# A change to a kernel

A Trainium2 kernel in Tile. Each change is traced through the code before it is run; then its result is given, and at the end why.

## The inputs

From the reference program:

~~~python
D_MODEL = 1024
BATCH = 1
SEQ = 512
DEPTH = 2
PLE_DIM = 256
Q_BLOCK = 128
RNN_WIDTH = 512
RNN_BLOCKS = 8
CONV_WIDTH = 4
LRU_C = 8.0
DSA_HEADS = 8
DSA_HEAD_DIM = 64
IDX_HEADS = 4
IDX_DIM = 64
DSA_TOPK_MAX = 256
MLA_HEADS = 16
MLA_Q_LORA = 512
MLA_KV_LORA = 256
MLA_NOPE = 64
MLA_ROPE = 32
MLA_V = 64
ROPE_BASE = 10000.0
D_FF = 4 * D_MODEL
DN_ALPHA = (2 * DEPTH) ** 0.25
DN_BETA = (8 * DEPTH) ** -0.25
LN_EPS = 1e-5
RMS_EPS = 1e-6
N_EVEN = (DEPTH + 1) // 2
N_ODD = DEPTH // 2
EVEN_SPLITS = (RNN_WIDTH, RNN_WIDTH, DSA_HEADS * DSA_HEAD_DIM, DSA_HEAD_DIM, DSA_HEAD_DIM,
               IDX_HEADS * IDX_DIM, IDX_DIM, IDX_HEADS)
EVEN_IN = sum(EVEN_SPLITS)
EVEN_MIX = RNN_WIDTH + DSA_HEADS * DSA_HEAD_DIM
MLA_DOWN = MLA_Q_LORA + MLA_KV_LORA + MLA_ROPE
MLA_MIX = MLA_HEADS * MLA_V
CTX_LEN = 256
GRID_W = 64
BLOCK = 128
WINDOW = 128
EPS = 1e-6
N_MOD = 6
D_FF_2 = 4 * D_MODEL
A_HEADS = 4
A_HEAD_DIM = D_MODEL // 8
A_WIDTH = A_HEADS * A_HEAD_DIM
B_HEADS = 8
def setup_inputs(seed=0):
    out = dict(first_inputs(seed))
    for name, value in second_inputs(seed + 1).items():
        if name != "x":
            out[name + "_2"] = value
    return out
def setup_inputs(seed=0):
    import zlib
    import numpy as np
    out = dict(_drawn_inputs(seed))
    spreads = {}
    factors = {'hy_conv_b': 6.707,
     'hy_ga_b': 8.0,
     'hy_gx_b': 8.0,
     'mla_q_norm': 8.0,
     'mla_kv_norm': 8.0,
     'norm1_g_2': 3.348,
     'mlstm_norm_g_2': 8.0,
     'swa_q_norm_g_2': 8.0,
     'swa_k_norm_g_2': 8.0,
     'swa_sink_2': 8.0,
     'c_q_norm_g_2': 8.0,
     'c_k_norm_g_2': 8.0}
    for name, (base, spread) in spreads.items():
        noise = np.random.default_rng([zlib.crc32(name.encode()), seed]).standard_normal(out[name].shape)
        drawn = base * np.exp(spread * noise) if base else spread * noise
        out[name] = __import__('jax').numpy.asarray(drawn.astype(out[name].dtype))
    for name, factor in factors.items():
        out[name] = (out[name] * factor).astype(out[name].dtype)
    return out
~~~

## The kernel

This version passes the check below. Parts that the changes do not touch are left out, as marked.

~~~python
import math
from contextlib import ExitStack, contextmanager
import concourse.bass as bass
import concourse.tile as tile
from concourse import mybir
from concourse._compat import with_exitstack
F32 = mybir.dt.float32
F32R = mybir.dt.float32r
BF = mybir.dt.bfloat16
AF = mybir.ActivationFunctionType
ALU = mybir.AluOpType
PSUM = bass.MemoryType.PSUM
P = 128
D = 1024
S = 512
NT = 4
# ... lines 17 to 21 left out
class Net:
    def __init__(self, ctx, tc, a):
        self.tc, self.nc, self.a = tc, tc.nc, a
# ... lines 25 to 36 stand in the diff
    def const(self, shape, dt=F32, name="c"):
        return self.cp.tile(shape, dt, name=self.nm(name))
    def raw(self, shape):
        return self.rawp.tile(shape, F32, tag="raw", name=self.nm("raw"))
    def wt(self, shape):
        return self.wtp.tile(shape, F32R, tag="wt", name=self.nm("wt"))
    def xrow(self):
        return self.xp.tile([P, D], F32, tag="x", name=self.nm("x"))
    def act(self, shape, dt=F32R):
        return self.actp.tile(list(shape), dt, tag="act", name=self.nm("act"))
    def sm(self, shape, dt=F32, tag="s", bufs=8):
        return self.smp.tile(list(shape), dt, tag=tag, name=self.nm("sm"), bufs=bufs)
    def ps(self, tag, shape=(P, 512)):
        pool, bufs = self.pst[tag]
        return pool.tile(list(shape), F32, tag=tag, name=self.nm(tag), bufs=bufs)
    @contextmanager
    def psum(self, **bufs):
        old = dict(self.pst)
        with self.tc.tile_pool(name=self.nm("ps"), bufs=1, space=PSUM) as p:
# ... lines 56 to 64 stand in the diff
    def split(self, hi, lo, src, scale=None):
        nc = self.nc
        if scale is None:
            nc.scalar.copy(hi, src)
            nc.vector.tensor_tensor(lo, src, hi.bitcast(F32), op=ALU.subtract)
# ... lines 70 to 85 stand in the diff
            self.nc.tensor.matmul(ps, lhsT=l, rhs=r, start=(i == 0), stop=(i == len(seq) - 1))
    def kview(self, w):
        return w.rearrange("(k p) n -> p k n", p=P)
    def bcast(self, t, vec):
        self.nc.sync.dma_start(t, bass.AP(tensor=vec.tensor, offset=vec.offset, ap=[[0, P], [1, vec.shape[0]]]))
        return t
    def new_xT(self, T=S, nk=8):
        return [[self.act([P, 4, T]) for _ in range(nk // 4)] for _ in range(2)]
    def xk(self, xT, k):
        return xT[0][k // 4][:, k % 4, :], xT[1][k // 4][:, k % 4, :]
    def to_T(self, row, xT, t, nk=8, c0=0):
        nc = self.nc
        for g in range(nk // 4):
            ps = self.ps("tp", [P, 4, P])
# ... lines 100 to 107 left out
    def layer_norm(self, row, g, b):
        nc = self.nc
        st = self.sm([P, 2, 6], tag="st", bufs=4)
# ... lines 111 to 114 left out
        rs = self.sm([P, 1])
        self.rsqrt(rs, mv[:, 1:2], 1.0, 1e-5)
# ... lines 117 to 143 stand in the diff
        nh = DFF // 512
        def up(c):
            hid = [self.act([P, 4, T]) for _ in range(2)]
            def ev(base):
                def f(i, ps):
                    r = tmp("r", [P, T], 2)
                    nc.scalar.activation(r, ps, AF.Relu)
                    nc.scalar.activation(hid[0][:, base + i, :], r, AF.Square)
                    q = tmp("q", [P, T], 2)
                    nc.vector.tensor_tensor(q, r, r, op=ALU.mult)
                    nc.vector.tensor_tensor(hid[1][:, base + i, :], q, hid[0][:, base + i, :].bitcast(F32), op=ALU.subtract)
                return f
            for s in range(2):
                c0 = c * 512 + s * 256
                self.lin_fm([w1v[:, :, c0:c0 + 256]], xT, T, ev(2 * s))
# ... lines 159 to 169 stand in the diff
            hid = up(c)
            if prev is not None:
                down(c - 1, prev)
            prev = hid
# ... lines 174 to 182 stand in the diff
    def setup(self):
        nc, a = self.nc, self.a
        self.ident = self.const([P, P], name="ident")
        nc.sync.dma_start(self.ident, a["c_ident"])
# ... lines 187 to 191 left out
        nc.vector.tensor_copy(self.identb, self.ident)
        nc.vector.tensor_copy(self.trib, self.tri)
# ... lines 194 to 199 stand in the diff
            rows.append(r)
        for i in range(2):
            xT = self.new_xT()
            for t in range(NT):
                self.to_T(rows[t], xT, t)
            if i == 0:
                mixT = self.hybrid(xT)
                w_out = a["hy_w_out"][0]
            else:
                mixT = self.mla(xT)
                w_out = a["mla_w_out"][0]
            with self.scope("post") as tmp:
                self.post(i, rows, mixT, w_out, tmp)
        return rows
# ... lines 214 to 220 stand in the diff
            nc.vector.scalar_tensor_tensor(z, z, ALPHA, ps, op0=ALU.mult, op1=ALU.add)
            if h == 1:
                self.layer_norm(rows[t], g1, b1)
                self.to_T(rows[t], hT, t)
        self.lin_tm(w_out, mixT, NT, ev)
        def evg(h, t, ps):
# ... lines 227 to 233 stand in the diff
        g2, b2 = (self.bcast(tmp(n[-1], [P, D]), a[n][i]) for n in ("ln2_g", "ln2_b"))
        def acc(h, t, ps, c):
            z = rows[t][:, h * 512:(h + 1) * 512]
            nc.vector.tensor_tensor(z, z, ps, op=ALU.add)
# ... lines 238 to 262 stand in the diff
        w = lambda c0, c1: wv[:, :, c0:c1]
        mixT = [[None, None], [None, None]]
        with self.scope("hy") as base:
            kk = base("kk")
            v = base("v", [P, NT, 64])
            iw = base("iw", [P, NT, 4])
            with self.scope("idx") as tmp:
# ... lines 270 to 272 left out
                def ev(i, ps):
                    nc.scalar.copy(ikk[0:64, :], ps[0:64])
                    nc.vector.tensor_copy(ikk[64:128, :], ps[0:64])
                    nc.scalar.copy(iwT, ps[64:68])
                self.lin_fm([w(1920, 1988)], xT, S, ev, tiles=[(0, 68)])
                pw = self.ps("tp", [P, NT, 4])
# ... lines 279 to 285 left out
                def ev(i, ps):
                    nc.scalar.copy(kk[0:64, :], ps[0:64])
                    nc.vector.tensor_copy(kk[64:128, :], ps[0:64])
                    nc.scalar.copy(vT, ps[64:128])
                self.lin_fm([w(1536, 1664)], xT, S, ev)
                pv = self.ps("tp", [P, NT, 64])
# ... lines 292 to 309 left out
    def select(self, t, iq, ikk, iw, base, tmp):
        nc = self.nc
        W = (t + 1) * P
        sc = tmp("sc", bufs=2)[:, :W]
        for h in range(4):
# ... lines 315 to 318 left out
            if h == 0:
                nc.vector.tensor_scalar(sc, ps[:, :W], 0.0, iw[:, t, 0:1], op0=ALU.max, op1=ALU.mult)
            else:
                r = tmp("r")
# ... lines 323 to 328 stand in the diff
            nc.vector.match_replace(sc, m8, sc, SENT)
        d = self.dm(t, base)
        nc.vector.tensor_scalar(sc, sc, 0.5 * SENT, BIG, op0=ALU.is_gt, op1=ALU.mult)
        nc.vector.tensor_tensor(d[:, :W], d[:, :W], sc, op=ALU.add)
# ... lines 333 to 339 left out
    def dsa(self, t, q, kk, v, d, mixT, tmp):
        nc = self.nc
        W = (t + 1) * P
        pt = [tmp(f"pt{e}", [P, NT, 4, P]) for e in range(2)]
        for h in range(8):
# ... lines 345 to 349 left out
            nc.scalar.activation(dh[:, :W], d[:, :W], AF.Copy, scale=2.0 ** -(h + 1))
            mn = self.sm([P, 1])
            nl = tmp("nl", bufs=3)
            nc.vector.tensor_tensor_reduce(out=nl[:, :W], in0=ps[:, :W], in1=dh[:, :W], scale=1.0, scalar=3e38,
                                           op0=ALU.add, op1=ALU.min, accum_out=mn)
            self.softmax_neg(nl[:, :W], nl[:, :W], mn)
            pp = self.ps("tp", [P, NT, P])
# ... lines 357 to 362 stand in the diff
                nc.tensor.matmul(po[par * 64:par * 64 + 64], lhsT=v[:, kb, :], rhs=pt[par][:, kb],
                                 start=(kb == 0), stop=(kb == t))
        sl = slice(t * P, (t + 1) * P)
        self.split(mixT[0][1][:, :, sl], mixT[1][1][:, :, sl], po)
    def rg_lru(self, w, xT, mixT, tmp):
        nc, a = self.nc, self.a
        pr = tmp("pr", [32, P])
# ... lines 370 to 372 left out
        pp = self.ps("tp", [P, 32])
# ... lines 374 to 390 left out
        for c in range(2):
            def ev(i, ps):
                f = 2 * c + i
                xr, y = un[:, f, :], xc[:, f, :]
                nc.scalar.copy(xr, ps)
                nc.vector.tensor_scalar(y, xr, pm[:, 12 + f:13 + f], pm[:, 16 + f:17 + f], op0=ALU.mult, op1=ALU.add)
                for j in range(3):
                    d = 3 - j
                    nc.vector.scalar_tensor_tensor(y[:, d:], xr[:, :S - d], pm[:, 4 * j + f:4 * j + f + 1], y[:, d:],
                                                   op0=ALU.mult, op1=ALU.add)
            self.lin_fm([w(c * 256, c * 256 + 256)], xT, S, ev)
        for f in range(4):
            pa, px = self.ps("mm"), self.ps("mm")
            nc.tensor.matmul(pa, lhsT=bd[0][:, f, :], rhs=xc[:, f, :], start=True, stop=True)
            nc.tensor.matmul(px, lhsT=bd[1][:, f, :], rhs=xc[:, f, :], start=True, stop=True)
            r, t, q = tmp("r"), tmp("t"), tmp("q")
            nc.scalar.activation(r, pa, AF.Tanh, scale=0.5, bias=hb[:, f:f + 1])
# ... lines 408 to 413 stand in the diff
            nc.vector.scalar_tensor_tensor(xc[:, f, :], r, 1.0, xc[:, f, :], op0=ALU.add, op1=ALU.mult)
        for f in range(4):
            nc.scalar.activation(un[:, f, :], un[:, f, :], AF.Sqrt, scale=-0.25)
# ... lines 417 to 419 left out
        for c in range(2):
            def ev(i, ps):
                f = 2 * c + i
                y, u = tmp("r"), tmp("q")
                nc.scalar.copy(y, ps)
                nc.scalar.activation(u, ps, AF.Square)
                nc.vector.tensor_scalar(u, u, 0.044715, 1.0, op0=ALU.mult, op1=ALU.add)
                nc.vector.tensor_tensor(u, u, y, op=ALU.mult)
                nc.scalar.activation(u, u, AF.Tanh, scale=GELU_C)
                nc.vector.scalar_tensor_tensor(u, u, 1.0, y, op0=ALU.add, op1=ALU.mult)
                nc.vector.scalar_tensor_tensor(av[:, f, :], u, 0.5, xc[:, f, :], op0=ALU.mult, op1=ALU.mult)
# ... lines 431 to 440 left out
        nc.scalar.activation(e, e, AF.Exp, scale=-1.0)
# ... lines 442 to 452 left out
    def mla(self, xT):
        nc, a = self.nc, self.a
        with self.scope("mla") as base:
            cqT = self.new_xT(nk=4)
            ck = self.act([P, 2, 2, S])
            ckT = (ck[:, 0], ck[:, 1])
            krT = base("krT", [32, S])
            with self.scope("down") as tmp:
                self.mla_down(xT, cqT, ckT, krT, tmp)
            ukv, uq = self.kview(a["mla_w_ukv"]), self.kview(a["mla_w_uq"])
            mixT = self.new_xT()
            with self.scope("att") as tmp:
                rc, sw = tmp("rc", [P, 2, S]), tmp("sw", [P, P])
# ... lines 466 to 472 stand in the diff
        return mixT
    def mla_down(self, xT, cqT, ckT, krT, tmp):
        nc, a = self.nc, self.a
        gn = tmp("gn", [P, 768])
        self.bcast(gn[:, 0:512], a["mla_q_norm"][0])
        self.bcast(gn[:, 512:768], a["mla_kv_norm"][0])
        cs = tmp("cs", [P, NT, 32])
        nc.gpsimd.dma_start(cs, a["c_mcs"].rearrange("t p c -> p t c"))
        def ev(h, t, ps):
            ms, rs = self.sm([P, 1]), self.sm([P, 1])
            n = 512 if h == 0 else 256
            y = tmp("y", bufs=3)
            nc.scalar.activation(y[:, :n], ps[:, :n], AF.Square, accum_out=ms)
            self.rsqrt(rs, ms, 1.0 / n, 1e-6)
            nc.vector.scalar_tensor_tensor(y[:, :n], ps[:, :n], rs[:, 0:1], gn[:, 512 * h:512 * h + n],
                                           op0=ALU.mult, op1=ALU.mult)
            if h == 0:
                self.to_T(y, cqT, t, nk=4)
                return
            kx, tm = self.sm([P, 32], tag="kx"), self.sm([P, 32], tag="kx")
            nc.vector.tensor_copy(kx, ps[:, 256:288])
            o1, o2 = y[:, 256:272], y[:, 272:288]
            co, si = cs[:, t, 0:16], cs[:, t, 16:32]
            nc.vector.tensor_tensor(o1, kx[:, 0:16], co, op=ALU.mult)
            nc.vector.tensor_tensor(tm[:, 0:16], kx[:, 16:32], si, op=ALU.mult)
            nc.vector.tensor_tensor(o1, o1, tm[:, 0:16], op=ALU.subtract)
            nc.vector.tensor_tensor(o2, kx[:, 16:32], co, op=ALU.mult)
            nc.vector.tensor_tensor(tm[:, 16:32], kx[:, 0:16], si, op=ALU.mult)
            nc.vector.tensor_tensor(o2, o2, tm[:, 16:32], op=ALU.add)
            pt = self.ps("tp", [P, 3, P])
            sl = slice(t * P, (t + 1) * P)
            for j in range(2):
                nc.tensor.transpose(pt[:, j, :], y[:, j * P:(j + 1) * P], self.ident)
            nc.tensor.transpose(pt[0:32, 2, :], y[:, 256:288], self.ident)
            self.split(ckT[0][:, :, sl], ckT[1][:, :, sl], pt[:, 0:2, :])
            nc.scalar.copy(krT[:, sl], pt[0:32, 2, :])
        self.lin_tm(a["mla_w_down"][0], xT, NT, ev, cols=((0, 512), (512, 800)))
# ... lines 510 to 522 stand in the diff
            if i < 2:
                for e in range(2):
                    nc.scalar.activation(q[i][0:64, e, :], ps[e * 64:e * 64 + 64], AF.Copy, scale=sc)
                return
            qr, q2 = base("qr"), base("q2")
            nc.scalar.activation(qr, ps, AF.Copy, scale=sc)
            p2 = self.ps("mm")
            nc.tensor.matmul(p2, lhsT=sw, rhs=qr, start=True, stop=True)
            nc.vector.tensor_tensor(q2, p2, rc[:, 1, :], op=ALU.mult)
            nc.vector.tensor_tensor(qr, qr, rc[:, 0, :], op=ALU.mult)
            for j in range(4):
                nc.vector.tensor_tensor(q[j // 2][64:96, j % 2, :], qr[32 * j:32 * j + 32], q2[32 * j:32 * j + 32],
                                        op=ALU.add)
        self.lin_fm([uq[:, :, g * 384:(g + 1) * 384]], cqT, S, ev)
# ... lines 537 to 548 stand in the diff
            for e in range(2):
                ps = self.ps("s")
                nc.tensor.matmul(ps[:, :W], lhsT=q[0:96, e, t * P:W], rhs=kk[0:96, e, :W], start=True, stop=False)
                nc.tensor.matmul(ps[:, t * P:W], lhsT=self.identb, rhs=self.trib, start=False, stop=True)
                mn, nl = self.sm([P, 1]), tmp("nl", bufs=3)
                nc.vector.tensor_reduce(mn, ps[:, :W], axis=mybir.AxisListType.X, op=ALU.min)
                self.softmax_neg(nl[:, :W], ps[:, :W], mn)
                pp = self.ps("tp", [P, NT, P])
                for kb in range(t + 1):
                    nc.tensor.transpose(pp[:, kb, :], nl[:, kb * P:(kb + 1) * P], self.ident)
                pt = tmp("pt", [P, NT, P], 3)
                nc.scalar.copy(pt[:, :t + 1, :], pp[:, :t + 1, :])
                pts.append(pt)
            for kb in range(t + 1):
                for e in range(2):
# ... lines 564 to 616 stand in the diff
        return t
    def modulate(self, rows, mod, v, i, xT, tmp):
        nc = self.nc
        sh, g = self.mod_row(tmp("sh", [P, D]), mod, v, i), self.mod_row(tmp("g", [P, D]), mod, v, i + 1)
        for t, r in enumerate(rows):
            h = tmp("h", [P, D], 2)
# ... lines 623 to 628 left out
    def gated_out(self, rows, w, mixT, mod, v, tmp):
        nc = self.nc
        gt = self.mod_row(tmp("gate", [P, D]), mod, v, 2)
        def ev(h, t, ps):
            sl = slice(h * 512, (h + 1) * 512)
            y = tmp("y", bufs=2)
            nc.vector.tensor_tensor(y, ps, gt[:, sl], op=ALU.mult)
            nc.vector.tensor_tensor(rows[t][:, sl], rows[t][:, sl], y, op=ALU.add)
        self.lin_tm(w, mixT, len(rows), ev)
    def gated_mlp(self, l, rows, mod, v):
        nc, a = self.nc, self.a
        n = len(rows)
        hT = self.new_xT(T=n * P)
        with self.scope("mod") as tmp:
            self.modulate(rows, mod, v, 3, hT, tmp)
        with self.scope("mlp") as tmp:
            gt = self.mod_row(tmp("gate", [P, D]), mod, v, 5)
            ys = [tmp("ys", [P, D], n) for _ in range(n)]
            def acc(h, t, ps, c):
                sl = slice(h * 512, (h + 1) * 512)
                y = ys[t][:, sl]
                if c == 0:
                    nc.scalar.copy(y, ps)
                else:
                    nc.vector.tensor_tensor(y, y, ps, op=ALU.add)
                if c == DFF // 512 - 1:
                    nc.vector.tensor_tensor(y, y, gt[:, sl], op=ALU.mult)
                    nc.vector.tensor_tensor(rows[t][:, sl], rows[t][:, sl], y, op=ALU.add)
# ... lines 657 to 665 stand in the diff
                    for t in range(2):
                        r = cx("c", [P, D], 2)
                        nc.sync.dma_start(r, a["ctx_2"][0, t * P:(t + 1) * P, :])
                        crow.append(r)
                    st = self.ab_layer(crow, mods[0], 1, None, keep)
                    self.gated_mlp(0, crow, mods[0], 1)
                    kv = self.c_keys_ctx(crow, mods[1], keep)
# ... lines 673 to 676 left out
    def ab_layer(self, rows, mod, v, st, keep):
        nc, a = self.nc, self.a
        n = len(rows)
        T = n * P
        ctx = st is None
        hT = self.new_xT(T=T)
        with self.scope("mod") as tmp:
            self.modulate(rows, mod, v, 0, hT, tmp)
        wv = self.kview(a["ab_w_in_2"][0])
        halves = lambda c0, c1: [[wv[:, g:g + 4, x:y] for x, y in zip(c0, c1)] for g in (0, 4)]
# ... lines 687 to 690 left out
        k0 = 0 if ctx else 2
        qbT, og = self.act([P, 4, T], F32), self.act([P, n, 512], F32)
        if True:
            with self.scope("ml") as ml:
# ... lines 695 to 697 left out
                with self.scope("qkv") as tmp:
# ... lines 699 to 702 left out
                    self.bcast(gbias, a["ab_gate_b_2"][0])
                    rope = None
# ... lines 705 to 711 stand in the diff
                                       rope and rope[:, t], tmp)
                        pt = self.ps("tp", [P, P])
                        nc.tensor.transpose(pt, y, self.ident)
# ... lines 715 to 721 stand in the diff
                        for j in range(4):
                            nc.tensor.transpose(pt[:, j, :], y[:, j].rearrange("p k d -> p (k d)"), self.ident)
# ... lines 724 to 735 stand in the diff
                qaT, kaT = self.act([P, 4, T], F32), self.act([P, 4, T], F32)
                for c in range(2):
                    self.lin_fm([wv[:, :, c * 256:c * 256 + 256]], hT, T,
                                lambda i, ps: nc.scalar.copy(qaT[:, 2 * c + i, :], ps))
                for c in range(2):
                    def ev_ka(i, ps):
                        f = 2 * c + i
                        nc.scalar.activation(kaT[:, f, :], ps, AF.Copy, scale=128 ** -0.5)
                        pt = self.ps("tp", [P, n, P])
                        for t in range(n):
                            nc.tensor.transpose(pt[:, t, :], kaT[:, f, t * P:(t + 1) * P], self.ident)
                        nc.scalar.copy(ktok[:, :, f * P:(f + 1) * P], pt)
                    self.lin_fm([wv[:, :, 512 + c * 256:768 + c * 256]], hT, T, ev_ka)
                mixT = self.new_xT(T=T)
                with self.scope("rec") as tmp, self.psum(qk=1, mb=1, ab=2):
                    self.mlstm(qaT, kaT, ktok, va, og, tk, n, st, ctx, mixT, tmp)
            with self.scope("swa") as tmp, self.psum(s2=2):
                self.swa(qbT, st, n, ctx, mixT, tmp)
# ... lines 754 to 771 stand in the diff
        sq, ms, rs = tmp("sq", bufs=2)[:, :n], self.sm([P, nh], tag="ms"), self.sm([P, nh], tag="ms")
        v = lambda x: x.rearrange("p (h d) -> p h d", d=d)
# ... lines 774 to 776 left out
        y = tmp("ny", bufs=2)[:, :n]
        nc.vector.tensor_tensor(v(y), v(ps), rs[:, :, None].to_broadcast([P, nh, d]), op=ALU.mult)
        gb = g[:, None, :].to_broadcast([P, nh, d])
        split = lambda x: x if len(out.shape) == 3 else x.rearrange("p (k j) d -> p k j d", k=2)
# ... lines 781 to 791 left out
        nc.vector.tensor_tensor(out, split(v(y)), split(v(z)), op=ALU.add)
    def gates(self, gt, n, st, ml):
        nc, a = self.nc, self.a
        T = n * P
        keep = {"g": ml("g_f", [P, n, 5, 36]), "b": ml("g_b", [P, n, 5, 4]), "cw": ml("cw", [P, 8, n])}
        with self.scope("gates") as tmp:
# ... lines 798 to 813 left out
                ps = self.ps("mm", [36, T])
# ... lines 815 to 825 left out
            for c in range(n):
                sl = slice(c * P, (c + 1) * P)
# ... lines 828 to 831 left out
            for c in range(n):
                sl = slice(c * P, (c + 1) * P)
# ... lines 834 to 839 left out
            for c in range(n):
                sl = slice(c * P, (c + 1) * P)
# ... lines 842 to 850 left out
            pc = self.ps("tp", [P, 8, n])
# ... lines 852 to 854 left out
                pt = self.ps("tp", [P, 5, 36])
# ... lines 856 to 858 left out
            pb = self.ps("tp", [P, n, 5, 4])
# ... lines 860 to 867 left out
    def mlstm(self, qaT, kaT, ktok, va, og, tk, n, st, ctx, mixT, tmp):
        nc, a = self.nc, self.a
        T = n * P
# ... lines 871 to 873 left out
        G, M, W, EM, IW = range(5)
        for h in range(4):
            qk = self.ps("qk", [P, T])
            for c in range(n):
                sl = slice(c * P, (c + 1) * P)
# ... lines 879 to 882 left out
            for d in range(2):
# ... lines 884 to 895 left out
                for s in range(n):
                    c = s if d == 0 else n - 1 - s
                    sl = slice(c * P, (c + 1) * P)
# ... lines 899 to 941 left out
            pt = self.ps("tp", [P, n, P])
# ... lines 943 to 945 left out
    def swa(self, qbT, st, n, ctx, mixT, tmp):
# ... lines 947 to 953 left out
        for t in range(n):
            if ctx:
                pieces, m0 = [(0, 256)], 0
            elif t == 0:
                pieces, m0 = [(256, 512), (0, 256)], 384
            else:
# ... lines 960 to 966 stand in the diff
                for j in range(4):
# ... lines 968 to 970 left out
                    for k0, k1 in pieces:
                        while k0 < k1:
                            w = min(k1 - k0, 512 - x % 512)
                            nc.tensor.matmul(ps[:, x:x + w], lhsT=qbT[o, j, t * P:(t + 1) * P], rhs=K[o, k0:k0 + w],
                                             start=True, stop=True)
                            x, k0 = x + w, k0 + w
# ... lines 977 to 986 left out
                for i, k in enumerate(keys):
                    pp = self.ps("tp", [P, 4, P])
# ... lines 989 to 991 left out
                    nc.scalar.copy(pt, pp)
                    nc.tensor.matmul(po[o], lhsT=V[:, k // P, o], rhs=pt, start=(i == 0), stop=(i == len(keys) - 1))
            sl = slice(t * P, (t + 1) * P)
            self.split(mixT[0][1][:, :, sl], mixT[1][1][:, :, sl], po)
    def c_keys(self, rows, hT, tmp, kT, vv, rope):
        nc, a = self.nc, self.a
# ... lines 998 to 1004 stand in the diff
            for j in range(2):
                nc.tensor.transpose(pt[:, j, :], y[:, j * P:(j + 1) * P], self.ident)
            sl = slice(t * P, (t + 1) * P)
            self.split(kT[0][:, :, sl], kT[1][:, :, sl], pt)
            self.split(vv[0][:, t, :], vv[1][:, t, :], ps[:, 256:512])
        self.lin_tmp([[wv[:, g:g + 4, 1024:1536]] for g in (0, 4)], hT, len(rows), ev)
    def c_keys_ctx(self, rows, mod, keep):
        kT = [keep(f"ck{i}", [P, 2, 256], dt=F32R) for i in range(2)]
        vv = [keep(f"cv{i}", [P, 2, 256], dt=F32R) for i in range(2)]
        hT = self.new_xT(T=256)
# ... lines 1015 to 1019 left out
    def c_layer(self, rows, mod, kv):
        nc, a = self.nc, self.a
        hT = self.new_xT()
        with self.scope("mod") as tmp:
            self.modulate(rows, mod, 0, 0, hT, tmp)
        with self.scope("c") as base:
            kl = ([base(f"lk{i}", [P, 2, S], dt=F32R) for i in range(2)],
                  [base(f"lv{i}", [P, NT, 256], dt=F32R) for i in range(2)])
            with self.scope("cq") as tmp:
                rope = tmp("rope", [P, NT, 2, P])
                nc.gpsimd.dma_start(rope, a["c_rope128"])
                self.c_keys(rows, hT, tmp, *kl, rope)
                gq = tmp("gq", [P, P])
                self.bcast(gq, a["c_q_norm_g_2"][0])
                nc.vector.tensor_scalar(gq, gq, -(128 ** -0.5), None, op0=ALU.mult)
# ... lines 1035 to 1041 stand in the diff
                        for j in range(4):
                            nc.tensor.transpose(pt[:, j, :], y[:, j * P:(j + 1) * P], self.ident)
                        sl = slice(t * P, (t + 1) * P)
                        self.split(qT[0][h][:, :, sl], qT[1][h][:, :, sl], pt)
                    self.lin_tmp([[wv[:, g:g + 4, h * 512:(h + 1) * 512]] for g in (0, 4)], hT, NT, ev)
            mixT = self.new_xT()
            with self.scope("cat") as tmp, self.psum(s2=2):
# ... lines 1049 to 1053 left out
    def c_attend(self, t, k, qT, kc, kl, mixT, tmp):
        nc = self.nc
        sl = slice(t * P, (t + 1) * P)
        ps_ = []
        for j in range(4):
            ps = self.ps("s2", [P, 1024])
            qh, ql = qT[0][k][:, j, sl], qT[1][k][:, j, sl]
            for x, kT in ((0, kl[0]), (512, kc[0])):
                self.mm3(ps[:, x:x + kT[0].shape[2]], [(qh, ql, kT[0][:, k, :], kT[1][:, k, :])])
            p, mn = tmp("p", [P, 768], 5), self.sm([P, 1])
# ... lines 1064 to 1070 stand in the diff
                nc.tensor.transpose(pp[:, j, :], ps_[j][:, i * P:(i + 1) * P], self.ident)
            ph, pl = tmp("ph", bufs=2, dt=F32R), tmp("pl", bufs=2, dt=F32R)
            self.split(ph, pl, pp.rearrange("p j q -> p (j q)"))
            vh, vl = (x[:, i % NT, k * P:(k + 1) * P] for x in (kl[1] if i < NT else kc[1]))
            for m, (l, r) in enumerate(((vh, ph), (vh, pl), (vl, ph))):
                nc.tensor.matmul(po, lhsT=l, rhs=r, start=(i == 0 and m == 0), stop=(i == 5 and m == 2))
        self.split(mixT[0][k][:, :, sl], mixT[1][k][:, :, sl], po.rearrange("p (j q) -> p j q", j=4))
# ... lines 1078 to 1139 left out
~~~

## The check

Each version is built for the chip and then run in the instruction-level simulator with its race detector on. The run must end, and the outputs must be finite and agree with the reference within bounds. A version can fail by a data race, a semaphore race, a deadlock, NaN or inf, wrong values, a read of memory that it has not written, or a refusal by the build. The simulator fills memory that was never written with NaN and refuses most reads of bytes that still belong to an earlier tile. Tile gives a tile its slot at its first write; tiles of one tag take their slots in the order in which the code first writes them, while other ready work may be reordered; a deadlock over slots is found when the kernel is built.

## Change 1, to the kernel above

~~~diff
--- before.py
+++ after.py
@@ -25,12 +25,14 @@
         pool = lambda **k: ctx.enter_context(tc.tile_pool(**k))
         self.cp = pool(name="const", bufs=1)
         self.rawp = pool(name="raw", bufs=2)
-        self.wtp = pool(name="wt", bufs=6)
+        self.wtp = pool(name="wt", bufs=10)
         self.xp = pool(name="x", bufs=4)
         self.actp = pool(name="act", bufs=8)
         self.smp = pool(name="sm", bufs=4)
         self.n = 0
         self.pst = {}
+        self.bg = []
+        self.dram = ctx.enter_context(tc.tile_pool(name="dram", bufs=1, space=bass.MemoryType.DRAM))
     def nm(self, s):
         self.n += 1
         return f"{s}_{self.n}"
@@ -56,9 +58,17 @@
             self.pst.update({k: (p, b) for k, b in bufs.items()})
             yield
         self.pst = old
+    def tick(self, n=1):
+        while n > 0 and self.bg:
+            n -= 1
+            if next(self.bg[0], None) is None:
+                self.bg.pop(0)
+    def drain(self):
+        while self.bg:
+            self.tick()
     @contextmanager
-    def scope(self, name):
-        with self.tc.tile_pool(name=self.nm(name), bufs=1) as p:
+    def scope(self, name, side="left"):
+        with self.tc.tile_pool(name=self.nm(name), bufs=1, side=side) as p:
             def tile_(tag, shape=(P, 512), bufs=1, dt=F32):
                 return p.tile(list(shape), dt, tag=tag, name=self.nm(tag), bufs=bufs)
             yield tile_
@@ -70,16 +80,33 @@
         else:
             nc.scalar.activation(hi, src, AF.Copy, scale=scale)
             nc.vector.scalar_tensor_tensor(lo, src, scale, hi.bitcast(F32), op0=ALU.mult, op1=ALU.subtract)
-    def weight(self, pieces):
+    def weight(self, pieces, cuts=()):
         k = pieces[0].shape[1]
         n = sum(p.shape[2] for p in pieces)
-        r, hi, lo = self.raw([P, k, n]), self.wt([P, k, n]), self.wt([P, k, n])
+        r = self.raw([P, k, n])
         c = 0
         for p in pieces:
             self.nc.sync.dma_start(r[:, :, c:c + p.shape[2]], p)
             c += p.shape[2]
-        self.split(hi, lo, r)
-        return hi, lo
+        parts = []
+        if cuts or k * n <= 1024:
+            e = [0, *cuts, n]
+            for c0, c1 in zip(e, e[1:]):
+                parts.append((0, k, c0, c1))
+        else:
+            parts = [(0, k // 2, 0, n), (k // 2, k, 0, n)]
+        held = []
+        for k0, k1, c0, c1 in parts:
+            hi, lo = self.wt([P, k1 - k0, c1 - c0]), self.wt([P, k1 - k0, c1 - c0])
+            self.split(hi, lo, r[:, k0:k1, c0:c1])
+            held.append((k0, k1, c0, c1, hi, lo))
+        def at(kk, x0, x1):
+            for k0, k1, c0, c1, hi, lo in held:
+                if k0 <= kk < k1 and c0 <= x0 and x1 <= c1:
+                    return hi[:, kk - k0, x0 - c0:x1 - c0], lo[:, kk - k0, x0 - c0:x1 - c0]
+            raise IndexError((kk, x0, x1))
+        at.shape = (k, n)
+        return at
     def mm3(self, ps, terms):
         seq = [(a, b) for a, _, b, _ in terms] + [(a, b) for a, _, _, b in terms] + [(a, b) for _, a, b, _ in terms]
         for i, (l, r) in enumerate(seq):
@@ -117,27 +144,29 @@
         nc.vector.scalar_tensor_tensor(row, row, mv[:, 0:1], g, op0=ALU.subtract, op1=ALU.mult)
         nc.vector.scalar_tensor_tensor(row, row, rs[:, 0:1], b, op0=ALU.mult, op1=ALU.add)
     def lin_fm(self, pieces, xT, T, evac, tiles=None):
-        hi, lo = self.weight(pieces)
-        nk = hi.shape[1]
-        n = hi.shape[2]
+        nk, n = pieces[0].shape[1], sum(p.shape[2] for p in pieces)
         tiles = tiles or [(c, P) for c in range(0, n, P)]
-        for i, (c, w) in enumerate(tiles):
+        w = self.weight(pieces, [c for c, _ in tiles[1:] if c % (1024 // nk) == 0])
+        for i, (c, m) in enumerate(tiles):
             ps = self.ps("mm", [P, T])
-            self.mm3(ps[:w], [(hi[:, k, c:c + w], lo[:, k, c:c + w], *self.xk(xT, k)) for k in range(nk)])
+            self.mm3(ps[:m], [(*w(k, c, c + m), *self.xk(xT, k)) for k in range(nk)])
             evac(i, ps)
+    def lin_tmp(self, groups, xT, nt, evac):
+        ws = [self.weight(p) for p in groups]
+        n = ws[0].shape[1]
+        for t in range(nt):
+            ps = self.ps("mm", [P, n])
+            sl = slice(t * P, (t + 1) * P)
+            terms = []
+            for k in range(4 * len(ws)):
+                xh, xl = self.xk(xT, k)
+                terms.append((xh[:, sl], xl[:, sl], *ws[k // 4](k % 4, 0, n)))
+            self.mm3(ps, terms)
+            evac(t, ps)
     def lin_tm(self, w, xT, nt, evac, nk=8, cols=((0, 512), (512, 1024))):
         wv = self.kview(w)
         for h, (c0, c1) in enumerate(cols):
-            ws = [self.weight([wv[:, g:g + 4, c0:c1]]) for g in range(0, nk, 4)]
-            for t in range(nt):
-                ps = self.ps("mm", [P, c1 - c0])
-                terms = []
-                for k in range(nk):
-                    xh, xl = self.xk(xT, k)
-                    terms.append((xh[:, t * P:(t + 1) * P], xl[:, t * P:(t + 1) * P],
-                                  ws[k // 4][0][:, k % 4, :], ws[k // 4][1][:, k % 4, :]))
-                self.mm3(ps, terms)
-                evac(h, t, ps)
+            self.lin_tmp([[wv[:, g:g + 4, c0:c1]] for g in range(0, nk, 4)], xT, nt, lambda t, ps: evac(h, t, ps))
     def mlp(self, w1, w2, xT, T, acc, tmp):
         nc = self.nc
         w1v, w2v = self.kview(w1), self.kview(w2)
@@ -159,11 +188,11 @@
             return hid
         def down(c, hid):
             for h in range(2):
-                hi, lo = self.weight([w2v[:, c * 4:c * 4 + 4, h * 512:(h + 1) * 512]])
+                w = self.weight([w2v[:, c * 4:c * 4 + 4, h * 512:(h + 1) * 512]])
                 for t in range(T // P):
                     ps = self.ps("mm")
                     self.mm3(ps, [(hid[0][:, k, t * P:(t + 1) * P], hid[1][:, k, t * P:(t + 1) * P],
-                                   hi[:, k, :], lo[:, k, :]) for k in range(4)])
+                                   *w(k, 0, 512)) for k in range(4)])
                     acc(h, t, ps, c)
         prev = None
         for c in range(nh):
@@ -174,9 +203,10 @@
         down(nh - 1, prev)
     def run(self, out):
         self.setup()
-        with self.psum(mm=3, s=2, tp=2, po=1):
+        with self.psum(mm=2, s=2, tp=2, po=1, ad=1):
             rows = self.first_block()
-        with self.psum(mm=2, tp=1, po=1):
+            self.drain()
+        with self.psum(mm=2, tp=2):
             self.second_block(rows)
         for t, r in enumerate(rows):
             self.nc.sync.dma_start(out[0, t * P:(t + 1) * P, :], r)
@@ -194,6 +224,7 @@
     def first_block(self):
         nc, a = self.nc, self.a
         rows = []
+        self.bg.append(self.ada_all())
         for t in range(NT):
             r = self.xrow()
             nc.sync.dma_start(r, a["x"][0, t * P:(t + 1) * P, :])
@@ -214,7 +245,8 @@
     def post(self, i, rows, mixT, w_out, tmp):
         nc, a = self.nc, self.a
         g1, b1 = (self.bcast(tmp(n[-1], [P, D]), a[n][i]) for n in ("ln1_g", "ln1_b"))
-        pp = self.ple_proj(i, tmp)
+        pTs = [self.ple_in(i, t, tmp) for t in range(NT)]
+        wp = self.weight([self.kview(a["ple_w_proj"][i])])
         hT = self.new_xT()
         def ev(h, t, ps):
             z = rows[t][:, h * 512:(h + 1) * 512]
@@ -227,7 +259,9 @@
             sl = slice(h * 512, (h + 1) * 512)
             th = tmp("th", bufs=2)
             nc.scalar.activation(th, ps, AF.Tanh, scale=0.5)
-            nc.vector.scalar_tensor_tensor(th, th, 1.0, pp[t][:, sl], op0=ALU.add, op1=ALU.mult)
+            pp = self.ps("mm")
+            self.mm3(pp, [(pTs[t][0][:, k, :], pTs[t][1][:, k, :], *wp(k, h * 512, h * 512 + 512)) for k in range(2)])
+            nc.vector.scalar_tensor_tensor(th, th, 1.0, pp, op0=ALU.add, op1=ALU.mult)
             z = rows[t][:, sl]
             nc.vector.scalar_tensor_tensor(z, z, ALPHA, th, op0=ALU.mult, op1=ALU.add)
         self.lin_tm(a["ple_w_gate"][i], hT, NT, evg)
@@ -238,25 +272,16 @@
             if c == DFF // 512 - 1 and h == 1:
                 self.layer_norm(rows[t], g2, b2)
         self.mlp(a["mlp_w1"][i], a["mlp_w2"][i], hT, S, acc, tmp)
-    def ple_proj(self, i, tmp):
-        nc, a = self.nc, self.a
-        pT = [tmp("pT", [P, 2, S], 2, F32R) for _ in range(2)]
-        for t in range(NT):
-            pr = tmp("pr", [P, 256], 2)
-            nc.sync.dma_start(pr, a["p"][i, 0, t * P:(t + 1) * P, :])
-            ps = self.ps("tp", [P, 2, P])
-            for j in range(2):
-                nc.tensor.transpose(ps[:, j, :], pr[:, j * P:(j + 1) * P], self.ident)
-            self.split(pT[0][:, :, t * P:(t + 1) * P], pT[1][:, :, t * P:(t + 1) * P], ps, scale=0.5)
-        hi, lo = self.weight([self.kview(a["ple_w_proj"][i])])
-        out = [tmp("pp", [P, D], 4) for _ in range(NT)]
-        for t in range(NT):
-            for h in range(2):
-                ps = self.ps("mm")
-                self.mm3(ps, [(pT[0][:, k, t * P:(t + 1) * P], pT[1][:, k, t * P:(t + 1) * P],
-                               hi[:, k, h * 512:(h + 1) * 512], lo[:, k, h * 512:(h + 1) * 512]) for k in range(2)])
-                nc.scalar.copy(out[t][:, h * 512:(h + 1) * 512], ps)
-        return out
+    def ple_in(self, i, t, tmp):
+        nc, a = self.nc, self.a
+        pr = tmp("pr", [P, 256])
+        nc.sync.dma_start(pr, a["p"][i, 0, t * P:(t + 1) * P, :])
+        ps = self.ps("tp", [P, 2, P])
+        for j in range(2):
+            nc.tensor.transpose(ps[:, j, :], pr[:, j * P:(j + 1) * P], self.ident)
+        pT = [tmp("pT", [P, 2, P], 8, F32R) for _ in range(2)]
+        self.split(pT[0], pT[1], ps, scale=0.5)
+        return pT
     def hybrid(self, xT):
         nc, a = self.nc, self.a
         wv = self.kview(a["hy_w_in"][0])
@@ -323,6 +348,7 @@
                 nc.scalar.activation(r[:, :W], ps[:, :W], AF.Relu)
                 nc.vector.scalar_tensor_tensor(sc, r[:, :W], iw[:, t, h:h + 1], sc, op0=ALU.mult, op1=ALU.add)
         nc.vector.tensor_tensor(sc[:, t * P:], sc[:, t * P:], self.tri, op=ALU.subtract)
+        self.tick(3)
         for _ in range(16):
             m8 = self.sm([P, 8], tag="m8")
             nc.vector.max(m8, sc)
@@ -357,6 +383,7 @@
             for kb in range(t + 1):
                 nc.tensor.transpose(pp[:, kb, :], nl[:, kb * P:(kb + 1) * P], self.ident)
             nc.scalar.copy(pt[h % 2][:, :t + 1, h // 2, :], pp[:, :t + 1, :])
+        self.tick(3)
         po = self.ps("po", [P, 4, P])
         for kb in range(t + 1):
             for par in range(2):
@@ -408,6 +435,7 @@
             nc.scalar.activation(av[:, f, :], r, AF.Exp, scale=c8h[:, f:f + 1], bias=c8h[:, f:f + 1])
             nc.scalar.activation(t, r, AF.Tanh, scale=c8h[:, f:f + 1], bias=c8h[:, f:f + 1])
             nc.scalar.activation(q, av[:, f, :], AF.Square)
+            self.tick(3)
             nc.vector.scalar_tensor_tensor(un[:, f, :], q, 1.0, t, op0=ALU.add, op1=ALU.mult)
             r = tmp("r")
             nc.scalar.activation(r, px, AF.Tanh, scale=0.5, bias=hb[:, 4 + f:5 + f])
@@ -466,7 +494,7 @@
                 nc.gpsimd.dma_start(rc, a["c_mrope"])
                 nc.gpsimd.dma_start(sw, a["c_swap"])
                 for g in range(4):
-                    q, kk = ([tmp(n, [P, 2, S], 3) for _ in range(2)] for n in "qk")
+                    q, kk = ([tmp(n, [P, 2, S], 2) for _ in range(2)] for n in "qk")
                     vr = self.mla_group(g, q, kk, ukv, uq, cqT, ckT, krT, rc, sw, tmp)
                     for i in range(2):
                         self.mla_pair(2 * g + i, q[i], kk[i], [vr[:, t, i * P:(i + 1) * P] for t in range(NT)], mixT, tmp)
@@ -510,13 +538,12 @@
     def mla_group(self, g, q, kk, ukv, uq, cqT, ckT, krT, rc, sw, base):
         nc = self.nc
         sc = -(96 ** -0.5)
-        wh, wl = self.weight([ukv[:, :, g * 512:(g + 1) * 512]])
+        w = self.weight([ukv[:, :, g * 512:(g + 1) * 512]])
         vr = base("v", [P, NT, 256], 2)
         for i in range(2):
             nc.gpsimd.dma_start(kk[i][64:96], krT[:, None, :].to_broadcast([32, 2, S]))
             ps = self.ps("mm")
-            cl = slice(i * P, (i + 1) * P)
-            self.mm3(ps, [(wh[:, k, cl], wl[:, k, cl], ckT[0][:, k, :], ckT[1][:, k, :]) for k in range(2)])
+            self.mm3(ps, [(*w(k, i * P, i * P + P), ckT[0][:, k, :], ckT[1][:, k, :]) for k in range(2)])
             for e in range(2):
                 nc.scalar.copy(kk[i][0:64, e, :], ps[e * 64:e * 64 + 64])
         def ev(i, ps):
@@ -537,12 +564,13 @@
         for t in range(NT):
             ps = self.ps("mm", [P, 256])
             sl = slice(t * P, (t + 1) * P)
-            self.mm3(ps, [(ckT[0][:, k, sl], ckT[1][:, k, sl], wh[:, k, 256:512], wl[:, k, 256:512]) for k in range(2)])
+            self.mm3(ps, [(ckT[0][:, k, sl], ckT[1][:, k, sl], *w(k, 256, 512)) for k in range(2)])
             nc.scalar.copy(vr[:, t, :], ps)
         return vr
     def mla_pair(self, j, q, kk, v, mixT, tmp):
         nc = self.nc
         po = self.ps("po")
+        self.tick(3)
         for t in range(NT):
             W = (t + 1) * P
             pts = []
@@ -564,53 +592,56 @@
                     nc.tensor.matmul(po[e * 64:e * 64 + 64, t * P:W], lhsT=v[kb][:, e * 64:e * 64 + 64],
                                      rhs=pts[e][:, kb, :], start=(kb == 0), stop=(kb == t))
         self.split(mixT[0][j // 4][:, j % 4, :], mixT[1][j // 4][:, j % 4, :], po)
-    def ada(self, tmp, dram):
+    def ada_start(self, tmp):
         nc, a = self.nc, self.a
         cr = tmp("cr", [16, P])
         nc.gpsimd.dma_start(cr[0:8], a["c_2"][0].rearrange("(k p) -> k p", p=P))
         nc.gpsimd.dma_start(cr[8:16], a["c_ctx_2"].rearrange("(k p) -> k p", p=P))
         pc = self.ps("tp", [P, 16])
         nc.tensor.transpose(pc, cr, self.ident[0:16, 0:16])
-        cx, th, sc = tmp("cx", [P, 16]), tmp("th", [P, 16]), tmp("sc", [P, 8, 2])
+        cx, th, sc = tmp("cx", [P, 16]), tmp("th", [P, 16]), tmp("sc", [P, 8, 32])
+        nc.gpsimd.memset(sc, 0.0)
         nc.scalar.copy(cx, pc)
         nc.scalar.activation(th, cx, AF.Tanh, scale=0.5)
         nc.vector.tensor_scalar(th, th, 1.0, 0.5, op0=ALU.add, op1=ALU.mult)
         for v in range(2):
             nc.vector.tensor_tensor(sc[:, :, v], th[:, 8 * v:8 * v + 8], cx[:, 8 * v:8 * v + 8], op=ALU.mult)
-        out = []
-        for l in range(2):
-            wv = self.kview(a["ada_w_2"][l])
-            md, bi, gn = (tmp(n, [P, 12, P]) for n in ("md", "bi", "gn"))
-            md_dram = dram.tile([2, 12, 4, P], F32, name=self.nm("mod"))
-            for x in (md, bi, gn):
-                nc.gpsimd.memset(x, 0.0)
-            bv = a["ada_b_2"][l].rearrange("(c j n) -> j c n", j=4, n=P)
+        return sc
+    def ada_all(self):
+        md = [self.dram.tile([2, 12, 4, P], F32, name=self.nm("mod")) for _ in range(2)]
+        self.mods = [m.rearrange("v c j n -> v (c j n)") for m in md]
+        with self.scope("ada", "right") as tmp:
+            sc = self.ada_start(tmp)
+            yield True
+            for l in range(2):
+                yield from self.ada(l, sc, md[l], tmp)
+    def ada(self, l, sc, md_dram, tmp):
+        nc, a = self.nc, self.a
+        wv = self.kview(a["ada_w_2"][l])
+        bi, gn = tmp("bi", [P, 12, P]), tmp("gn", [P, 4, P])
+        rows = lambda v, c, nch: bass.AP(tensor=v.tensor, offset=v.offset + c * 512,
+                                         ap=[[P, 4], [0, 32], [512, nch], [1, P]])
+        nc.gpsimd.dma_start(bi, rows(a["ada_b_2"][l], 0, 12))
+        nc.gpsimd.dma_start(gn[:, 0:2], rows(a["norm1_g_2"][l], 0, 2))
+        nc.gpsimd.dma_start(gn[:, 2:4], rows(a["norm2_g_2"][l], 0, 2))
+        gain = {2: 0, 3: 1, 8: 2, 9: 3}
+        for c in range(12):
+            ps = self.ps("ad", [P, P])
+            for kh in range(2):
+                r = tmp("raw", [P, 4, 512], 2)
+                nc.sync.dma_start(r, wv[:, 4 * kh:4 * kh + 4, c * 512:(c + 1) * 512])
+                for k in range(4):
+                    for j in range(4):
+                        nc.tensor.matmul(ps[32 * j:32 * j + 32], lhsT=sc[:, 4 * kh + k, :], rhs=r[:, k, j * P:(j + 1) * P],
+                                         start=(kh + k == 0), stop=(kh == 1 and k == 3))
+                yield True
+            md = tmp("md", [P, P], 2)
+            nc.vector.tensor_tensor(md, ps, bi[:, c, :], op=ALU.add)
+            if c in gain:
+                nc.vector.scalar_tensor_tensor(md, md, 1.0, gn[:, gain[c]], op0=ALU.add, op1=ALU.mult)
             for j in range(4):
-                for v in range(2):
-                    nc.gpsimd.dma_start(bi[32 * j + v:32 * j + v + 1], bv[j:j + 1])
-                    for c, n in ((2, "norm1_g_2"), (8, "norm2_g_2")):
-                        nc.gpsimd.dma_start(gn[32 * j + v:32 * j + v + 1, c:c + 2],
-                                            a[n][l].rearrange("(c j n) -> j c n", j=4, n=P)[j:j + 1])
-            for c in range(12):
-                ps = self.ps("mm", [P, P])
-                for kh in range(2):
-                    r = self.raw([P, 4, 512])
-                    nc.sync.dma_start(r, wv[:, 4 * kh:4 * kh + 4, c * 512:(c + 1) * 512])
-                    for k in range(4):
-                        for j in range(4):
-                            nc.tensor.matmul(ps[32 * j:32 * j + 2], lhsT=sc[:, 4 * kh + k, :],
-                                             rhs=r[:, k, j * P:(j + 1) * P], start=(kh + k == 0),
-                                             stop=(kh == 1 and k == 3))
-                for j in range(4):
-                    sl = slice(32 * j, 32 * j + 2)
-                    nc.vector.tensor_tensor(md[sl, c, :], ps[sl], bi[sl, c, :], op=ALU.add)
-            for c in (2, 8):
-                nc.vector.scalar_tensor_tensor(md[:, c:c + 2], md[:, c:c + 2], 1.0, gn[:, c:c + 2],
-                                               op0=ALU.add, op1=ALU.mult)
-            for j in range(4):
-                nc.gpsimd.dma_start(md_dram[:, :, j, :], md[32 * j:32 * j + 2])
-            out.append(md_dram.rearrange("v c j n -> v (c j n)"))
-        return out
+                nc.gpsimd.dma_start(md_dram[:, c, j, :], md[32 * j:32 * j + 2])
+            yield True
     def mod_row(self, t, mod, v, i):
         src = mod[v, i * D:(i + 1) * D]
         self.nc.gpsimd.dma_start(t, bass.AP(tensor=src.tensor, offset=src.offset, ap=[[0, P], [1, D]]))
@@ -657,9 +688,8 @@
             self.mlp(a["mlp_w1_2"][l], a["mlp_w2_2"][l], hT, n * P, acc, tmp)
     def second_block(self, rows):
         nc, a = self.nc, self.a
-        with self.tc.tile_pool(name="dram", bufs=1, space=bass.MemoryType.DRAM) as dram:
-            with self.scope("ada") as tmp:
-                mods = self.ada(tmp, dram)
+        mods = self.mods
+        if True:
             with self.scope("ckv") as keep:
                 with self.scope("cx") as cx:
                     crow = []
@@ -705,7 +735,7 @@
                     if not ctx:
                         rope = tmp("rope", [P, NT, 2, 64])
                         nc.gpsimd.dma_start(rope, a["c_rope64"])
-                    def ev_gk(h, t, ps):
+                    def ev_gk(t, ps):
                         nc.vector.tensor_tensor(gt[:, t, :], ps[:, 0:16], gbias, op=ALU.add)
                         y = tmp("ky", [P, P], 2)
                         self.head_norm(y.rearrange("p (h d) -> p h d", d=64), ps[:, 16:144], 2, 64, ngk,
@@ -715,7 +745,7 @@
                         nc.scalar.copy(st["k"][:, (k0 + t) * P:(k0 + t + 1) * P], pt)
                         nc.scalar.copy(st["v"][:, k0 + t, :], ps[:, 144:272])
                     self.lin_tmp(halves((2048, 2576), (2064, 2832)), hT, n, ev_gk)
-                    def ev_qb(h, t, ps):
+                    def ev_qb(t, ps):
                         y = tmp("qy", [P, 4, 2, 64], 2)
                         self.head_norm(y.rearrange("p j k d -> p k j d"), ps, 8, 64, ngq, rope and rope[:, t], tmp)
                         pt = self.ps("tp", [P, 4, P])
@@ -724,12 +754,12 @@
                         nc.scalar.copy(qbT[:, :, t * P:(t + 1) * P], pt)
                     self.lin_tmp(halves((2064,), (2576,)), hT, n, ev_qb)
                 tk = self.gates(gt, n, st, ml)
-                self.lin_tmp(halves((1024,), (1536,)), hT, n, lambda h, t, ps: nc.scalar.copy(
+                self.lin_tmp(halves((1024,), (1536,)), hT, n, lambda t, ps: nc.scalar.copy(
                     va[:, t, :, 0:128], ps.rearrange("p (h d) -> p h d", d=P)))
                 gh = ml("gh")
                 self.bcast(gh, a["mlstm_norm_g_2"][0])
                 nc.vector.tensor_scalar(gh, gh, 0.5, None, op0=ALU.mult)
-                def ev_og(h, t, ps):
+                def ev_og(t, ps):
                     nc.scalar.activation(og[:, t, :], ps, AF.Tanh, scale=0.5)
                     nc.vector.scalar_tensor_tensor(og[:, t, :], og[:, t, :], 1.0, gh, op0=ALU.add, op1=ALU.mult)
                 self.lin_tmp(halves((1536,), (2048,)), hT, n, ev_og)
@@ -754,18 +784,6 @@
         with self.scope("out") as tmp:
             self.gated_out(rows, a["ab_w_out_2"], mixT, mod, v, tmp)
         return st
-    def lin_tmp(self, halves, xT, nt, evac):
-        ws = [self.weight(p) for p in halves]
-        w = ws[0][0].shape[2]
-        for t in range(nt):
-            ps = self.ps("mm", [P, w])
-            terms = []
-            for k in range(4 * len(ws)):
-                xh, xl = self.xk(xT, k)
-                terms.append((xh[:, t * P:(t + 1) * P], xl[:, t * P:(t + 1) * P],
-                              ws[k // 4][0][:, k % 4, :], ws[k // 4][1][:, k % 4, :]))
-            self.mm3(ps, terms)
-            evac(0, t, ps)
     def head_norm(self, out, ps, nh, d, g, rope, tmp, eps=1e-6):
         nc = self.nc
         n = nh * d
@@ -960,7 +978,7 @@
                 pieces, m0 = [(0, 256), (256 + (t - 1) * P, min(768, 256 + (t + 2) * P))], 0
             keys = [k for p in pieces for k in range(p[0], p[1], P)]
             W = len(keys) * P
-            po = self.ps("po", [P, 4, P])
+            po = self.ps("mm", [P, 4, P])
             for kv in range(2):
                 o = slice(kv * 64, kv * 64 + 64)
                 ps_ = []
@@ -998,7 +1016,7 @@
         wv = self.kview(a["c_w_in_2"][0])
         gk = tmp("gk", [P, P])
         self.bcast(gk, a["c_k_norm_g_2"][0])
-        def ev(h, t, ps):
+        def ev(t, ps):
             y = tmp("ky", [P, 256], 2)
             self.head_norm(y.rearrange("p (h d) -> p h d", d=P), ps[:, 0:256], 2, P, gk, rope and rope[:, t], tmp)
             pt = self.ps("tp", [P, 2, P])
@@ -1035,7 +1053,7 @@
                 wv = self.kview(a["c_w_in_2"][0])
                 qT = self.new_xT()
                 for h in range(2):
-                    def ev(_, t, ps):
+                    def ev(t, ps):
                         y = tmp("qy", bufs=2)
                         self.head_norm(y.rearrange("p (h d) -> p h d", d=P), ps, 4, P, gq, rope[:, t], tmp)
                         pt = self.ps("tp", [P, 4, P])
@@ -1064,7 +1082,7 @@
             nc.vector.tensor_reduce(mn, ps[:, :768], axis=mybir.AxisListType.X, op=ALU.min)
             self.softmax_neg(p, ps[:, :768], mn)
             ps_.append(p)
-        po = self.ps("po")
+        po = self.ps("mm")
         for i in range(6):
             pp = self.ps("tp", [P, 4, P])
             for j in range(4):
~~~

### Trace

1. The hunks in order.
- Pools: `wt` goes from 6 to 10 slots; a DRAM pool and the list `self.bg` are added.
- `tick`, `drain`, and `scope(side=)` appear.
- `weight` cuts each weight into parts, each with its own hi and lo `wt` tile, and returns the accessor `at`.
- `lin_fm`, `lin_tmp`, `lin_tm` and `down` use that accessor.
- `run`: PSUM is mm=2, s=2, tp=2, po=1, ad=1 in the first block, then mm=2, tp=2.
- `first_block` queues `ada_all`.
- `post`: `ple_proj` becomes `ple_in` plus a weight `wp`, which `evg` reads.
- `tick(3)` is added in `select`, `dsa`, `rg_lru` and `mla_pair`.
- MLA `q`/`k` buffers go from 3 to 2, and `mla_group` uses `w(...)`.
- `ada` becomes a generator with tags `raw`, `md`, `bi`, `gn` and bank `ad`.
- `second_block` takes `self.mods`; the evacuation callbacks lose `h`; `po` becomes `mm` in `swa` and `c_attend`.

2. Part shapes in `weight`. A [P,4,512] weight has k*n = 2048 and no cuts, so `parts = [(0, k // 2, 0, n), (k // 2, k, 0, n)]`: two parts of [P,2,512], 4 KiB per partition each. `lin_fm` with nk=8, n=256 uses `1024 // nk` = 128, cuts at 128 and makes [P,8,128], again 4 KiB. The `uq` call (nk=4, n=384) cuts at 256 only, giving [P,4,256] and [P,4,128]; its tiles at 0, 128 and 256 each lie in one part. The 68-column call gives a single [P,8,68]. `ukv` has k*n = 1024, so one part [P,2,512] and every `w(k, ...)` is found. `ple_w_proj` is [P,2,1024]: parts (0,1) and (1,2), 4 KiB each, and `wp(k, h*512, h*512+512)` lies inside. No `IndexError` arises in these calls. The pool costs 40 KiB against 48 before.

3. Slots of `wt`: how many tiles must be alive together? An ordinary `lin_tmp` call with two groups makes 2 groups × 2 parts × 2 (hi, lo) = 8 tiles, under 10. `lin_fm` makes at most 4. `mla_group` holds 2 tiles of `w` while `lin_fm` on `uq` takes 4: 6. `down` takes 4. Those fit.

4. The `post` case is different. `wp = self.weight([self.kview(a["ple_w_proj"][i])])` stands before `self.lin_tm(w_out, mixT, NT, ev)`. It writes four `wt` tiles: hi and lo of k=0, hi and lo of k=1. Their readers are in `evg`: `self.mm3(pp, [(pTs[t][0][:, k, :], ..., *wp(k, h * 512, h * 512 + 512)) ...])`. That runs inside `self.lin_tm(a["ple_w_gate"][i], hT, NT, evg)`, for h=0 and h=1, t=0..3. So the four slots come free only after the last gate evacuation.

5. Counting from `wp`, on an otherwise empty ring: slots 0–3 are `wp`. Then `lin_tm(w_out)` at h=0 runs `ws = [self.weight(p) for p in groups]`. Group 0 takes slots 4–7. Group 1 part 0 (k=4,5) takes slots 8 and 9. Group 1 part 1 (k=6,7) needs two more, for a total of 12 tiles against 10 slots. Can one of the first ten be released first?

6. Release of `wp`: its readers follow `th`, computed from the gate's matmul, whose stationary operand is `hT`. `hT` is written by `to_T(rows[t], hT, t)` in `ev` at h == 1, after `layer_norm`, thus after both halves of `w_out`. The reader `mm3(pp, ...)` has no direct input from `hT`, so could it be moved forward? It reads `pTs` and `wp` only. For t=0, h=0 it could be scheduled early, but `pp = self.ps("mm")` comes from the two-slot `mm` ring, whose tiles are first written in code order, behind all 8 `mm` tiles of `w_out`. It cannot pass them.

7. Release of the `w_out` tiles in slots 4–9: each is read for t=0..3, since `terms` takes `*ws[k // 4](k % 4, 0, n)` in every t. The group for t=0 has k=6 and k=7 among its first eight matmuls, and cannot be evacuated without the missing part. With mm=2, t=0 and t=1 may open; t=2 needs the bank that t=0 holds. Reordering the early-k matmuls of t=0 and t=1 does not reach the t=2 and t=3 readers, so slots 4–9 stay taken.

8. So tile 11's first write waits on slots held by tiles whose readers wait on tile 11. Could the `wp` split be delayed behind the `w_out` splits? Tiles of one tag are first written in code order, so no. The old `ple_proj` consumed its weight before `w_out`; the new form keeps it. The cycle is in every schedule, at i=0 already.

9. Places that a build could refuse sooner. The `ada` scope holds sc 1 KiB, bi 6 KiB, gn 2 KiB, raw 16 KiB, md 1 KiB and small tiles, about 26.7 KiB; `wt` gives back 8 KiB, and `post` drops `pp` (16 KiB) and half of `pT`. The total with the unprinted constants cannot be formed. PSUM: 2+2+2+1+1 = 8 banks; the second block has 4, plus 4 for `s2=2` at two banks each, or 4 for `qk, mb, ab`: 8. It fits. Whether unprinted `mlstm` lines ask for `po` cannot be seen.

10. The `ad` matmuls: `ps[32 * j:32 * j + 32]` is one quadrant per j, each starting with `start=(kh + k == 0)`. The Trainium skill's PSUM page says the bits are cleared per bank and written quadrants, so the four groups do not disturb each other. The memset of `sc` covers columns 2–31. `bi` and `gn` are filled on all 128 partitions through `[0, 32]`. `drain` ends the generator before the first PSUM scope closes, and `self.mods` is set at its first `next`. The queue of steps is long (2 × 12 × 3 + 1 = 73) but finite. These close.

11. Weighing: the slot cycle in `post` is certain from printed lines, 12 live `wt` tiles over 10 slots. A space refusal is only possible and its sum cannot be formed. The forecast is that the build finds the deadlock.

Verdict before the run: it deadlocks (chance of passing: 5 in 100).

### Result

The version was refused by the build.

~~~text
ValueError: Not enough space for pool "att_1087" with 44.5 kb per partition, max_allocated=0 in MemoryType.SB. There was 38.25 kb per partition left
  Pool allocated at kernel.py:71
  line 1155, in kernel: tile_kernel(tc, aps, out)
~~~

## Trying a fix

The message says that pool "att" needs 44.5 kb and 38.25 kb are left, 6.25 short. Recounted: `rc` 4, `sw` 0.5, `q` and `k` 16, `v` 8, `qr` and `q2` 4, `nl` 6, `pt` 6: 44.5. The change keeps the right-side `ada` scope, about 26.6, open until `drain`; its `raw` tag takes 16. A repair must free 6.25 while `mla_pair` still ticks. Loading two k-planes per `raw` tile frees 8 and keeps two slots; draining before `mla` would undo the interleaving. Steps 4 to 8 hold too: `wp` plus one half of `w_out` needs 12 `wt` tiles over 10 slots, and moving `wp` only to the gate leaves 12. Loading one half of `wp` inside `evg` makes 8 + 2.

~~~diff
--- before.py
+++ after.py
@@ -247,5 +247,5 @@
         g1, b1 = (self.bcast(tmp(n[-1], [P, D]), a[n][i]) for n in ("ln1_g", "ln1_b"))
         pTs = [self.ple_in(i, t, tmp) for t in range(NT)]
-        wp = self.weight([self.kview(a["ple_w_proj"][i])])
+        wpv, wps = self.kview(a["ple_w_proj"][i]), {}
         hT = self.new_xT()
         def ev(h, t, ps):
@@ -260,6 +260,8 @@
             th = tmp("th", bufs=2)
             nc.scalar.activation(th, ps, AF.Tanh, scale=0.5)
+            if t == 0:
+                wps[h] = self.weight([wpv[:, :, sl]])
             pp = self.ps("mm")
-            self.mm3(pp, [(pTs[t][0][:, k, :], pTs[t][1][:, k, :], *wp(k, h * 512, h * 512 + 512)) for k in range(2)])
+            self.mm3(pp, [(pTs[t][0][:, k, :], pTs[t][1][:, k, :], *wps[h](k, 0, 512)) for k in range(2)])
             nc.vector.scalar_tensor_tensor(th, th, 1.0, pp, op0=ALU.add, op1=ALU.mult)
             z = rows[t][:, sl]
@@ -628,12 +630,13 @@
         for c in range(12):
             ps = self.ps("ad", [P, P])
-            for kh in range(2):
-                r = tmp("raw", [P, 4, 512], 2)
-                nc.sync.dma_start(r, wv[:, 4 * kh:4 * kh + 4, c * 512:(c + 1) * 512])
-                for k in range(4):
+            for kh in range(4):
+                r = tmp("raw", [P, 2, 512], 2)
+                nc.sync.dma_start(r, wv[:, 2 * kh:2 * kh + 2, c * 512:(c + 1) * 512])
+                for k in range(2):
                     for j in range(4):
-                        nc.tensor.matmul(ps[32 * j:32 * j + 32], lhsT=sc[:, 4 * kh + k, :], rhs=r[:, k, j * P:(j + 1) * P],
-                                         start=(kh + k == 0), stop=(kh == 1 and k == 3))
-                yield True
+                        nc.tensor.matmul(ps[32 * j:32 * j + 32], lhsT=sc[:, 2 * kh + k, :], rhs=r[:, k, j * P:(j + 1) * P],
+                                         start=(kh + k == 0), stop=(kh == 3 and k == 1))
+                if kh % 2 == 1:
+                    yield True
             md = tmp("md", [P, P], 2)
             nc.vector.tensor_tensor(md, ps, bi[:, c, :], op=ALU.add)
~~~

The ada scope shrinks by 8 kb, so 46.25 kb stand against 44.5 for "att". The tick count and the order of the products stay. In `post` eight gate tiles and two projection tiles fill the ten `wt` slots exactly, and the next half's tiles wait only on finished readers. The remaining risks are a fault in left-out second-block lines or a further one hidden by the space refusal. Passing is more likely than not. Chance of passing: 72 in 100.

The patched version was refused by the build.

~~~text
ValueError: Unable to balance aps with more than 3 dims for APs bi_60_311 and in_ada_b_2_dram with shapes [128, 12, 1, 128] and [4, 32, 12, 128]; aps [[1536, 128], [128, 12], [1, 1], [1, 128]] and [[128, 4], [0, 32], [512, 12], [1, 128]]
  Generated at kernel.py:626
  line 1157, in kernel: with tile.TileContext(nc) as tc:
~~~

### A second try, on top of the first

The run shows the first fault gone: the build no longer names "att". Another fault that it hid now shows. The message names the DMA into `bi`, destination [128, 12, 1, 128], source [4, 32, 12, 128]. `rows` gives the source four dims: four column groups at step 128, 32 copies at step 0, twelve chunks at step 512 and 128 elements. The destination has one partition dim of 128; the source's four dims exceed the three dims named. The new `rows` of the change set it off, and both `gn` loads carry the same slip with two chunks. A repair must give each DMA three dims and still fill all 128 partitions. One DMA per group `j` does so: destination partitions 32j to 32j+31, source offset `j * P`, dims 32, `nch`, 128.

~~~diff
--- before.py
+++ after.py
@@ -622,9 +622,11 @@
         wv = self.kview(a["ada_w_2"][l])
         bi, gn = tmp("bi", [P, 12, P]), tmp("gn", [P, 4, P])
-        rows = lambda v, c, nch: bass.AP(tensor=v.tensor, offset=v.offset + c * 512,
-                                         ap=[[P, 4], [0, 32], [512, nch], [1, P]])
-        nc.gpsimd.dma_start(bi, rows(a["ada_b_2"][l], 0, 12))
-        nc.gpsimd.dma_start(gn[:, 0:2], rows(a["norm1_g_2"][l], 0, 2))
-        nc.gpsimd.dma_start(gn[:, 2:4], rows(a["norm2_g_2"][l], 0, 2))
+        rows = lambda v, j, nch: bass.AP(tensor=v.tensor, offset=v.offset + j * P,
+                                         ap=[[0, 32], [512, nch], [1, P]])
+        for j in range(4):
+            o = slice(32 * j, 32 * j + 32)
+            nc.gpsimd.dma_start(bi[o], rows(a["ada_b_2"][l], j, 12))
+            nc.gpsimd.dma_start(gn[o, 0:2], rows(a["norm1_g_2"][l], j, 2))
+            nc.gpsimd.dma_start(gn[o, 2:4], rows(a["norm2_g_2"][l], j, 2))
         gain = {2: 0, 3: 1, 8: 2, 9: 3}
         for c in range(12):
~~~

Each load now has matching shapes, [32, 12, 128] or [32, 2, 128], in three dims, and the four groups write every partition once, so `md` reads no unwritten bias or gain. The element for group j, chunk c and position n is still c * 512 + j * 128 + n. No space is added. What may remain is a fault in slot scheduling or in the second block that this refusal still hid. Chance of passing: 77 in 100.

The patched version passed the check.

The run confirms that the patched version builds and passes; it was not run on a chip. It cures the space and DMA-shape faults. The `wt` and `gn` hunks are not proven alone.

It gives up loading `wp` before `w_out`, and uses smaller, more numerous `ada` loads. "would undo the interleaving" is too wide: the ticks in `hybrid` would stay. "wait only on finished readers" is false: the next half waits on gate matmuls still to run, though without a cycle.

## Why change 1 failed

The deciding rule is that all pools open at one time must fit one partition. The build enforces it, and the Trainium skill's SBUF page gives about 208 KiB usable. Before the change `ada` ran in `second_block`, after the MLA scope had closed, so the two never stood together. The change saved 8 KiB in `wt` and 8 KiB in `q`/`k`, less than the 26.625 KiB that `ada` then kept open.

The second rule concerns the shape of a DMA: the build must bring each of the two access patterns to at most three dims. A partition dim made of group and copy uses two of them, which leaves one where chunk and element need two. The old loads named single partition rows of `bi` and `gn`, so the group and copy dims never stood in one pattern.

On a chip. The build refuses this version, so no program exists and nothing reaches a chip.

The trace in hindsight. Step 9 stopped at "The total with the unprinted constants cannot be formed." That is true of the total, but the step never added up `att`, and it set savings in `post` against a scope that overlaps `att` too. A lower bound needs no unprinted line: `raw` 16, `wt` 40, `x` 16, `act` 64, `krT` 2, `ada` 26.625 and `att` 44.5 give 209.125 KiB, already over about 208. So step 11 was wrong to weigh a space refusal as "only possible", and its forecast that the build finds the deadlock did not come true.

One smaller slip in step 9: `pT` is not halved (2 × 4 KiB became 8 × 1 KiB); besides the loss of `pp`, only `pr` shrinks.

Step 10 checked which partitions the `bi` and `gn` loads fill, but not how many dims each DMA carries, and closed the point too early.

The `wt` cycle of steps 4 to 8 follows from the code, but no run reported it. The patched version avoids it by holding two projection tiles beside the eight gate tiles, which fills the ring exactly.

To carry over. When a change keeps a scope open across other scopes, add its bytes to every pool that opens meanwhile; a lower bound from the printed pools can already pass the limit though some tiles are not printed.
